# A change to a kernel

A Trainium2 kernel in raw Bass. Each change is traced through the code before it is run; then its result is given, and at the end why.

## The inputs

From the reference program:

~~~python
D_MODEL = 1024
BATCH = 1
SEQ = 256
DEPTH = 1
CHUNK = 64
Q_BLOCK = 128
SB_HEADS = 8
SB_HEAD_DIM = 64
SB_WIDTH = SB_HEADS * SB_HEAD_DIM
RW_HEADS = 8
RW_HEAD_DIM = 64
RW_WIDTH = RW_HEADS * RW_HEAD_DIM
W_LORA = 64
A_LORA = 64
G_LORA = 128
GN_EPS = RW_HEAD_DIM * 1e-5
N_BRANCH = 2
SB_COLS = 3 * SB_WIDTH
RW_COLS = 3 * RW_WIDTH + W_LORA + A_LORA + G_LORA
GATE_COLS = N_BRANCH * D_MODEL
IN_COLS = SB_COLS + RW_COLS + GATE_COLS
D_FF = ((8 * D_MODEL + 3 * 256 - 1) // (3 * 256)) * 256
RMS_EPS = 1e-6
MEM_LEN = 256
ATT_WIDTH = D_MODEL // 2
HEAD_DIM = 64
N_ATT_HEADS = ATT_WIDTH // HEAD_DIM
CONV_WIDTH = D_MODEL - ATT_WIDTH
CONV_K = 3
DILATED_PATTERNS = ((128, 1), (512, 4), (2048, 16))
N_MEM_HEADS = 4
MEM_HEAD_DIM = D_MODEL // N_MEM_HEADS
D_FF_2 = 4 * D_MODEL
NORM_EPS = 1e-6
NEG_INF = -1e30
IN_COLS_2 = 3 * ATT_WIDTH + 3 * CONV_WIDTH
_drawn_inputs = setup_inputs
def setup_inputs(seed=0):
    out = dict(first_inputs(seed))
    for name, value in second_inputs(seed + 1).items():
        if name != "x":
            out[name + "_2"] = value
    return out
def setup_inputs(seed=0):
    import zlib
    import numpy as np
    out = dict(_drawn_inputs(seed))
    spreads = {}
    factors = {'lnx_b': 4.558,
     'g_mix_2': 6.088,
     'g_attn_out_2': 8.0,
     'g_conv_out_2': 8.0,
     'g_xattn_2': 8.0,
     'g_mem_2': 8.0,
     'g_mlp_2': 7.439,
     'g_final_2': 2.725}
    for name, (base, spread) in spreads.items():
        noise = np.random.default_rng([zlib.crc32(name.encode()), seed]).standard_normal(out[name].shape)
        drawn = base * np.exp(spread * noise) if base else spread * noise
        out[name] = __import__('jax').numpy.asarray(drawn.astype(out[name].dtype))
    for name, factor in factors.items():
        out[name] = (out[name] * factor).astype(out[name].dtype)
    return out
~~~

## The kernel

This version passes the check below. Parts that the changes do not touch are left out, as marked.

~~~python
import concourse.bass as bass
from concourse import mybir
from contextlib import ExitStack
import numpy as np
P = 128
SEQ = 256
NT = SEQ // P
D = 1024
KD = D // P
HW = 512
NPAIR = HW // P
HD = 64
NH = HW // HD
CHUNK = 64
# ... lines 15 to 20 left out
MEM_HEADS = 4
RING = 3
# ... lines 23 to 39 left out
        at = sum(x.shape[1] for x in parts[kind])
# ... lines 41 to 70 left out
def block_kernel(nc, A, out, dbg=None):
# ... lines 72 to 79 left out
    with ctx:
        def at(name, kb, shape, dt=f32):
            return nc.alloc_sbuf_tensor_at(name, shape, dt, offset=BASE + int(kb * KB))
        sems = {}
        def sem(name):
            if name not in sems:
                sems[name] = ctx.enter_context(nc.semaphore(name))
            return sems[name]
# ... lines 88 to 99 left out
        W = 109
# ... lines 101 to 154 left out
        mh = at("mh", A0, [P, KD, SEQ], f32r)
        ml = at("ml", A0 + 8, [P, KD, SEQ], f32r)
        gmix = at("gmix", W + 38, [P, D])
        gffn = at("gffn", W + 42, [P, D])
        gfin = at("gfin", W + 46, [P, D])
        tmp = at("tmp", W + 16, [P, NT, D])
        junk = at("junk", W + 54, [P, D])
        dg_ = at("dg", W + 24, [P, NT, P])
        dg = {n: dg_ for n in ("n1", "n2", "n3", "n4", "n5")}
# ... lines 164 to 177 left out
        m2h = at("m2h", W + 28, [P, KD, SEQ], f32r)
        m2l = at("m2l", W + 36, [P, KD, SEQ], f32r)
        dz = at("dz", W + 50, [P, 2, 384])
        dp = at("dp", W + 53, [P, 2, 384])
        dq = at("dq", W + 56, [P, 2, 384])
        km = at("km", W + 59, [P, KD, SEQ])
        crs = at("crs", W + 67, [P, SEQ])
        ars = at("ars", W + 68, [P, SEQ])
        memhl = at("memhl", W + 71, [P, KD, 2, SEQ], f32r)
        memh, meml = memhl[:, :, 0], memhl[:, :, 1]
# ... lines 188 to 195 stand in the diff
        HALVES = ("p1", "p2", "fin")
        TURNED = ("n1", "mem", "n2", "n3", "n4", "n5")
        LATER = ("n1", "mem", "n2", "n3", "n4", "n5")
        EVENTS = {"sq": {n: 2 * NT if n in HALVES else NT for n in ORDER},
                  "sd": {n: 1 if n in LATER else NT for n in ORDER},
                  "x": {n: 2 * NT for n in ("n2", "n3", "n4", "n5", "fin")},
# ... lines 202 to 205 left out
        for n in ("T", "hi", "xT"):
            EVENTS[n] = {n: KD for n in TURNED}
# ... lines 208 to 211 left out
        PS = ctx.enter_context(nc.psum_tensor("PS", [P, 8 * 512], f32))
        def bank(b):
            return PS[:, b * 512:(b + 1) * 512]
        HALVED = {"qk": 4, "gate": 8, "km": 2, "qk2": 3, "fill": 16, "qm": 6}
# ... lines 216 to 229 left out
        def col(i, n=1):
            return small[:, i:i + n]
        EPS, GEPS = 0, 1
        NORM = {n: 2 + 6 * i for i, n in enumerate(["n1", "p1", "n2", "p2", "n3", "mem", "att", "n4", "n5", "fin"])}
        DMX, DL, DRL = 62, 78, 94
        SQ2 = 126
        MMX, MSUM = 110, 118
# ... lines 237 to 244 left out
        def rows_unit(w, k0, k, c0=0, n=D):
            units.append((lambda s: w[bass.ds(k0 * P + s, k * P), c0:c0 + n].rearrange("(k p) n -> p k n", p=P), n))
# ... lines 247 to 271 left out
        U_O2 = [rows_unit(A["w_out_2"], k, 2) for k in O2_TILE]
        U_QM = [cols_unit(A["w_q_mem_2"], 256 * c) for c in range(4)]
        U_OM = [rows_unit(A["w_o_mem_2"], 2 * i, 2) for i in range(4)]
# ... lines 275 to 304 left out
        def first(f):
# ... lines 306 to 362 left out
        def _(pe):
            def mm(o, l, r, start, stop, **kw):
                return nc.tensor.matmul(o, l, r, start=start, stop=stop, **kw)
# ... lines 366 to 372 left out
            def by_feature(u, hi, lo, b, st=None, between=None, later=0, amidst=None):
# ... lines 374 to 376 left out
                if st and u not in EARLY:
                    for k in range(kt):
                        pe.wait_ge(norm_sem(st, "hi"), nth(st, "hi", k + 1))
                        for f in range(n // P):
                            o = PS[:, b * 512 + f * SEQ:b * 512 + (f + 1) * SEQ]
                            fs = slice(f * P, (f + 1) * P)
                            mm(o, wh[:, k, fs], hi[:, k, :], k == 0 and f == 0, False, skip_group_check=True)
                            mm(o, wl[:, k, fs], hi[:, k, :], False, False, skip_group_check=True)
                        if between and k == 0:
                            between(k)
# ... lines 387 to 392 left out
                if u in EARLY:
                    w = EARLY[u]
                    for part in range(UNIT // w):
                        ks = range(part * w // n, (part + 1) * w // n)
                        if between:
                            between(part)
# ... lines 399 to 419 left out
                for f in range(n // P):
                    o = PS[:, b * 512 + f * SEQ:b * 512 + (f + 1) * SEQ]
                    for k in range(kt):
                        if amidst:
                            amidst(f, k)
                        fs = slice(f * P, (f + 1) * P)
                        mm(o, wh[:, k, fs], hi[:, k, :], k == 0, False)
                        mm(o, wh[:, k, fs], lo[:, k, :], False, False)
                        last = mm(o, wl[:, k, fs], hi[:, k, :], False, k == kt - 1)
                    if between and f < n // P - 1:
                        between(f)
                last.then_inc(sem("units_used"), 1)
            def by_feature_wide(u, both, banks, later=0, before=None, between=None, amidst=None, first=None):
                n = units[u][1]
                wh, wl = split(u, n, later)
                for f in range(2):
                    if before:
                        before(f)
                    fs = slice(f * P, (f + 1) * P)
                    o = bank(banks[f])
                    for k in range(KD):
                        if amidst:
                            amidst(f, k)
                        mm(o, wh[:, k, fs], both[:, k].rearrange("p a t -> p (a t)"), k == 0, False, skip_group_check=True)
                    for k in range(KD):
                        last = mm(o[:, 0:SEQ], wl[:, k, fs], both[:, k, 0], False, k == KD - 1, skip_group_check=True)
                    if f == 0:
                        if first:
                            last.then_inc(sem(first), 1)
# ... lines 449 to 455 stand in the diff
                nc_ = n // 512
                if end:
                    steps = [(k, t, c) for t in range(NT) for c in range(nc_) for k in range(kt)]
                else:
                    steps = [(k, t, c) for k in range(kt) for t in range(NT) for c in range(nc_)]
                for k, t, c in steps:
# ... lines 462 to 467 stand in the diff
                    if end and k == kt - 1 and (t, c) != (NT - 1, nc_ - 1):
                        last.then_inc(sem("part_done"), 1)
                        if between:
                            between(t, c)
                last.then_inc(sem("units_used"), 1)
# ... lines 473 to 478 left out
            def transpose_in(st, src, b, ready):
                for t in range(NT):
                    for f in range(KD):
# ... lines 482 to 486 left out
            def keys_around(st, u):
                def amidst(f, k):
                    if f == 1 and k in (0, 6):
                        for g in range(KD):
# ... lines 491 to 494 left out
            def early_rows(st):
                def between(t, c):
                    if (t, c) == (1, 0):
                        row_ready(st, 0, 0)
                        for g in (0, 1, 2, 3):
                            turn_in(st, xres, 0, g, alone)
                        row_ready(st, 0, 1)
                        for g in (4, 5, 6, 7):
                            turn_in(st, xres, 0, g, alone)
                return between
# ... lines 505 to 512 left out
            def scale_row(st, b):
                pe.wait_ge(norm_sem(st, "dg"), nth(st, "dg", 1))
                sts = ("mem", "n2") if st == "n2" else (st,)
                for n, s_ in enumerate(sts):
# ... lines 517 to 525 left out
            def first_rows(c):
                pe.wait_ge(sem(f"x_loaded{c}"), 16)
                for g in range(4 * c, 4 * c + 4):
                    for t in range(NT):
                        turn_in("n1", xres, t, g, first)
# ... lines 531 to 599 left out
            def pairs(l, r, done, b=2, crossed=False):
                for tt in range(NT):
                    for j in range(NPAIR):
                        for c in range(2):
                            ts = slice(tt * P + c * CHUNK, tt * P + (c + 1) * CHUNK)
# ... lines 605 to 720 left out
            for p_ in range(NPAIR):
# ... lines 722 to 730 left out
                last.then_inc(sem("logits"), 1)
# ... lines 732 to 752 left out
                last.then_inc(sem("pair_values"), 1)
# ... lines 754 to 864 left out
            for i, u in enumerate(U_O):
                pe.wait_ge(sem("merged"), i // 2 + 1)
                by_token(u, mh, ml, 2 * i, 4, i == 0, i == 3)
# ... lines 868 to 870 left out
            pe.wait_ge(norm_sem("mem", "xT"), nth("mem", "xT", KD))
            keys_around("n2", U_KM[0])
            def ffn(i, n=0):
                later = FF_STEP * n
                if i < FF_CHUNKS:
# ... lines 876 to 879 left out
                    else:
                        if i == 1:
                            pe.wait_ge(sem("summed"), halved("km", 1))
# ... lines 883 to 888 left out
                if i:
                    pe.wait_ge(sem("ff_h"), i + FF_BODY * n)
                    by_token(U_F["d", i - 1], fh[(i - 1) % 2], fl[(i - 1) % 2], 0, 4, i == 1, i == FF_CHUNKS, later)
# ... lines 892 to 899 left out
            for i, u in enumerate(U_QK2):
# ... lines 901 to 906 left out
                elif i == 3:
                    pe.wait_ge(sem("summed"), halved("km", 2))
                by_feature_wide(u, xhl, QK2_BANKS[i])
            pe.wait_ge(sem("summed"), halved("qk2", 1))
            by_token(U_V2[0], xh, xl, 0, 2, True, False)
            def dilated_logits(p_):
# ... lines 913 to 915 left out
                    pe.wait_ge(sem("logits_read"), NPAIR + p_)
                for e in range(2):
                    mm(PS[:, (4 + e) * 512:(4 + e) * 512 + P], q2[half(e), p_, 0:P], k2[half(e), p_, 0:P], True, True)
                for e in range(2):
# ... lines 920 to 935 stand in the diff
                for e in range(2):
                    last = mm(PS[half(e), o + P:o + SEQ], v2[:, 1, head(2 * p_ + e)], dq[:, e, SEQ:384], False, True, skip_group_check=True)
                last.then_inc(sem("pair_values"), 1)
            def dilated_fill(i):
                if i == 0:
                    pe.wait_ge(sem("summed"), halved("qk2", 3))
                by_feature_wide(FILL2[i], xhl if i < 6 else memhl, (0, 1), first="first_tile",
# ... lines 943 to 949 left out
            by_token(U_V2[1], xh, xl, 4, 2, False, True)
# ... lines 951 to 958 left out
            by_token(U_VM[0], memh, meml, 0, VM_BANKS, True, False)
            sum_rows(lambda j: an[:, j, :], 1, 2)
            by_token(U_VM[1], memh, meml, 2, VM_BANKS, False, False)
            by_token(U_VM[2], memh, meml, 4, VM_BANKS, False, False)
            sum_rows(lambda j: cv[:, 1, j, :], 2, 3)
            by_token(U_VM[3], memh, meml, 6, VM_BANKS, False, True)
            for i, u in enumerate(U_O2):
                pe.wait_ge(sem("half_xT"), NPAIR if i < 2 else 2 * NPAIR)
                if i == 0:
                    pe.wait_ge(sem("vm_ready"), 2)
                    pe.wait_ge(sem("c_sd"), 2)
                if i == 3:
                    pe.wait_ge(sem("vm_ready"), 4)
                by_token(u, m2h, m2l, O2_TILE[i], 0, i == 0, i == 3, 0, early_rows("n4") if i == 3 else None)
            late_rows("n4")
            def queries(i):
                by_feature_wide(U_QM[i], xhl, (0, 1), first="first_tile",
                                before=(lambda f: pe.wait_ge(sem("summed"), halved("qm", 2 * i - 3 + f))) if i > 1 else None)
            for i in range(2):
                if i == 0:
                    by_feature(U_QM[i], xh, xl, 2, "n4", lambda k: last_rows("n4"))
                    scale_row("n4", 3)
# ... lines 981 to 1017 stand in the diff
            logits(1)
# ... lines 1019 to 1034 stand in the diff
                if i < FF2_CHUNKS:
                    if i >= 2:
                        pe.wait_ge(sem("mlp_out"), i - 1 + FF2_BODY * n)
                    if i == 0:
                        by_feature(U_M["u", i], xh, xl, 2, "n5", lambda k: last_rows("n5"))
                        scale_row("n5", 3)
                    else:
                        by_feature_wide(U_M["u", i], xhl, MLP_BANKS[i % 2], later)
                if i:
                    pe.wait_ge(sem("mlp_h"), i + FF2_BODY * n)
                    by_token(U_M["d", i - 1], fh[(i - 1) % 2], fl[(i - 1) % 2], 0, 4, i == 1, i == FF2_CHUNKS, later)
# ... lines 1046 to 1068 left out
        def _(act):
            chain = [0]
            def A_(o, i, f, **kw):
                return nc.scalar.activation(o, i, f, **kw)
# ... lines 1073 to 1076 left out
            def second_halves(dst, banks):
                return A_(dst, tiles(banks)[:, :, 1], ACT.Copy)
            def hi(u, n=0, step=0):
                if u >= NU:
                    return
                act.wait_ge(raw_loaded[u % RING], 16 * (u // RING + 1) + 16 * (step // RING) * n)
                if u >= RING:
                    act.wait_ge(sem("units_used"), u - RING + 1 + step * n)
                A_(whi[u % RING][:], raw[u % RING][:], ACT.Copy).then_inc(sem("hi_done"), 1)
# ... lines 1086 to 1093 left out
            def deviation_halves(st, src, ready):
                c = NORM[st]
                for t in range(NT):
                    ready(t, 0)
                    A_(junk[:, 0:512], src(t, 0), ACT.Square, accum_out=col(c + t)).then_inc(norm_sem(st, "sq"), 1)
# ... lines 1099 to 1101 left out
                    A_(junk[:, 512:D], src(t, 1), ACT.Square, accum_out=col(c + 4 + t)).then_inc(norm_sem(st, "sq"), 1)
                    act.wait_ge(norm_sem(st, "sq"), nth(st, "sq", 2 * t + 2))
                    A_(col(c + 2 + t), col(c + 4 + t), ACT.Sqrt, scale=1.0 / D, bias=col(SQ2 + t)).then_inc(norm_sem(st, "sd"), 1)
            def squares(st, src, t):
                if t:
                    act.wait_ge(norm_sem(st, "sq"), nth(st, "sq", t))
                A_(junk[:], src, ACT.Square, accum_out=col(NORM[st] + t)).then_inc(norm_sem(st, "sq"), 1)
            def root(st):
                c = NORM[st]
                act.wait_ge(norm_sem(st, "sq"), nth(st, "sq", NT))
                A_(col(c + 2, NT), col(c, NT), ACT.Sqrt, scale=1.0 / D, bias=col(EPS)).then_inc(norm_sem(st, "sd"), 1)
            def row_out(st, dst, b, n=SEQ):
                act.wait_ge(norm_sem(st, "row"), nth(st, "row", 1))
                A_(dst, PS[:, b * 512:b * 512 + n], ACT.Copy).then_inc(norm_sem(st, "rs"), 1)
# ... lines 1116 to 1120 left out
                        .then_inc(norm_sem(st, "hi"), 1)
# ... lines 1122 to 1190 left out
            for t in range(NT):
                A_(sv[:, t, :], bank(2 + t), ACT.Copy, scale=col(NORM["n1"] + 4 + t)).then_inc(sem("sv_ready"), 1)
# ... lines 1193 to 1199 left out
            def values_tile(tt):
                act.wait_ge(sem("tok_T"), 2 + tt)
                A_(vt_[:, tt, :], bank(7), ACT.Copy).then_inc(sem("tok_ready"), 1)
# ... lines 1203 to 1210 left out
            for p_ in range(NPAIR):
                act.wait_ge(sem("logits"), p_ + 1)
# ... lines 1213 to 1222 left out
                A_(lfh[:], st2[:], ACT.Copy).then_inc(sem("sb_hi"), 1)
# ... lines 1224 to 1234 left out
                if p_:
                    act.wait_ge(sem("pair_values"), p_)
# ... lines 1237 to 1249 left out
            act.wait_ge(sem("pair_values"), NPAIR)
            for j in range(2):
                A_(sboh[:, 2 * j:2 * j + 2, :], bank(6 + j).rearrange("p (f t) -> p f t", f=2), ACT.Copy).then_inc(sem("sbo_hi"), 1)
# ... lines 1253 to 1259 left out
            def y_round(tt):
                act.wait_ge(sem("y_done"), tt + 1)
                A_(rwoh[:, :, tt * P:(tt + 1) * P], yc[:, :, tt * P:(tt + 1) * P], ACT.Copy).then_inc(sem("rwo_hi"), 1)
# ... lines 1263 to 1282 left out
            for i, u in enumerate(U_RO):
                act.wait_ge(sem("merge_sum"), i + 1)
                A_(mh[:, 4 * i:4 * i + 4, :], gates[:, 4 * i:4 * i + 4, :], ACT.Copy).then_inc(sem("merged_hi"), 1)
# ... lines 1286 to 1296 left out
            def post(st, base, u, b):
                deviation_halves(st, lambda t, c: bank(b + 2 * t + c), lambda t, c: part_ready(base, u, t, c))
            def pre(st, g, place, last_of, filler=0):
                act.wait_ge(norm_sem(st, "x"), nth(st, "x", 2))
                squares(st, xres[:, 0, :], 0)
                round_T(st, g, xh, 0, range(KD), place, last_of)
# ... lines 1303 to 1307 left out
                if filler:
                    act.wait_ge(sem("units_used"), U_KM[filler - 1] + 1)
                    second_halves(km[:, 2 * filler - 2:2 * filler, :], KM_BANKS).then_inc(sem("second"), 1)
# ... lines 1311 to 1314 left out
            def ffn(i, n=0):
# ... lines 1316 to 1335 left out
                A_(fh[i % 2][:].rearrange("p f t -> p (f t)"), fb[i % 2][:], ACT.Copy).then_inc(sem("ff_hi"), 1)
# ... lines 1337 to 1351 left out
            for i in range(1, 4):
                act.wait_ge(sem("units_used"), U_QK2[i] + 1)
                second_halves((q2, k2)[i // 2][:, 2 * (i % 2):2 * (i % 2) + 2, :], QK2_BANKS[i]).then_inc(sem("second"), 1)
                hi(U_QK2[i] + RING)
# ... lines 1356 to 1362 stand in the diff
                                  accum_out=col(DL + 4 * p_ + 2 * t + e))
                last.then_inc(sem("pair_weights"), 1)
            def fill_tile(i, f):
                return cv[:, i // 2, 2 * (i % 2) + f, :] if i < 6 else km[:, 2 * (i - 4) + f, :]
            def fill_second(i):
                for f in range(2):
# ... lines 1369 to 1372 left out
                    A_(fill_tile(i, f), bank(f)[:, SEQ:], ACT.Copy).then_inc(sem("second"), 1)
            dilated_exp(0)
            after(U_V2[1])
            for t in range(NT):
                A_(v2[:, t, :], bank(2 + t), ACT.Copy, scale=col(NORM["n3"] + 4 + t)).then_inc(sem("v2_ready"), 1)
# ... lines 1378 to 1391 stand in the diff
            def row_root(dst, n, b):
                act.wait_ge(sem("c_ss"), n)
                A_(dst[:], PS[:, b * 512:b * 512 + SEQ], ACT.Sqrt, scale=1.0 / HW, bias=col(EPS)).then_inc(sem("c_sd"), 1)
            def half_round(n, src):
                for j in range(NPAIR):
                    act.wait_ge(sem("half_n"), NPAIR * n + j + 1)
                    A_(m2h[:, NPAIR * n + j, :], src[:, j, :], ACT.Copy).then_inc(sem("half_hi"), 1)
            act.wait_ge(sem("pair_values"), NPAIR + NPAIR)
# ... lines 1400 to 1407 left out
            def values_evac(t):
                for c in range(2):
                    part_ready(PART_VM, U_VM[3], t, c)
                    A_(vm[:, t, c * 512:(c + 1) * 512], bank(VM_BANKS[2 * t + c]), ACT.Copy, scale=col(NORM["mem"] + 4 + t)) \
                        .then_inc(sem("vm_ready"), 1)
            values_evac(0)
            half_round(1, cv[:, 0])
            values_evac(1)
# ... lines 1416 to 1441 stand in the diff
            nc.scalar.preload_act_table_set("exp_and_others")
            def queries_second(i):
                for f in range(2):
                    if f:
                        act.wait_ge(sem("units_used"), U_QM[i] + 1)
# ... lines 1447 to 1468 stand in the diff
            for u in U_OM[:3]:
                hi(u + RING)
            pre("n5", "g_mlp_2", alone, alone_last)
            hi(U_OM[3] + RING)
            row_out("n5", rs, 3)
# ... lines 1474 to 1499 left out
            A_(xn[:, 1, 0:512], xn[:, 1, 0:512], ACT.Copy, scale=col(NORM["fin"] + 5)).then_inc(sem("result_act"), 1)
# ... lines 1501 to 1504 left out
        def _(dve):
# ... lines 1506 to 1511 left out
            def lo(u, n=0, step=0):
                if u >= NU:
                    return
                dve.wait_ge(sem("hi_done"), u + 1 + step * n)
                V.tensor_tensor(wlo[u % RING][:], raw[u % RING][:], whi[u % RING][:].bitcast(f32), ALU.subtract) \
                    .then_inc(sem("unit_split"), 1)
            def summed(dst, banks):
                return V.tensor_tensor(dst, tiles(banks)[:, :, 0], dst, ALU.add)
            def inverse(st):
                c = NORM[st]
                dve.wait_ge(norm_sem(st, "sd"), nth(st, "sd", 1))
                link(V.reciprocal(col(c + 4, NT), col(c + 2, NT)))
                for t in range(NT):
                    last = V.tensor_scalar(dg[st][:, t, :], C("ident"), col(c + 4 + t), None, ALU.mult)
# ... lines 1526 to 1528 left out
            def two(b):
                return bank(b).rearrange("p (f t) -> p f t", f=2)
            def rest_T(st, g, hi_, lo_, f0, fs, place, last_of):
                for f in fs:
                    dve.wait_ge(norm_sem(st, "hi"), nth(st, "hi", last_of(f) + 1))
                    b, c = place(f)
                    V.scalar_tensor_tensor(out=lo_[:, f0 + f, :], in0=PS[:, b * 512 + c * SEQ:b * 512 + (c + 1) * SEQ],
                                           scalar=par_col(g, f), in1=hi_[:, f0 + f, :].bitcast(f32),
                                           op0=ALU.mult, op1=ALU.subtract).then_inc(norm_sem(st, "xT"), 1)
            V.memset(col(EPS), 1e-6)
            V.memset(col(GEPS), HD * 1e-5).then_inc(sem("eps_set"), 1)
# ... lines 1540 to 1560 left out
            for i, u in enumerate(U_RW):
# ... lines 1562 to 1581 left out
                if i == 4:
# ... lines 1583 to 1587 left out
                    V.tensor_tensor(sg[:], cs[:], sg[:], ALU.subtract).then_inc(sem("cs"), 1)
# ... lines 1589 to 1672 left out
            def gate_unit(i):
# ... lines 1674 to 1681 left out
                if i % 2 == 0:
                    dve.wait_ge(sem("sb_hi"), i // 2 + 1)
                    dve.wait_ge(sem("sb_masked"), i // 2 + 1)
                    V.tensor_tensor(lfl[:], st2[:], lfh[:].bitcast(f32), ALU.subtract).then_inc(sem("sb_lf"), 1)
# ... lines 1686 to 1745 left out
            def y_rest(tt):
                dve.wait_ge(sem("rwo_hi"), tt + 1)
                t = slice(tt * P, (tt + 1) * P)
                V.tensor_tensor(rwol[:, :, t], yc[:, :, t], rwoh[:, :, t].bitcast(f32), ALU.subtract).then_inc(sem("rwo"), 1)
# ... lines 1750 to 1752 left out
            for j in range(2):
                dve.wait_ge(sem("sbo_hi"), j + 1)
                V.tensor_tensor(sbol[:, 2 * j:2 * j + 2, :], bank(6 + j).rearrange("p (f t) -> p f t", f=2),
                                sboh[:, 2 * j:2 * j + 2, :].bitcast(f32), ALU.subtract).then_inc(sem("sb_evac"), 2)
# ... lines 1757 to 1780 left out
            for i, u in enumerate(U_RO):
# ... lines 1782 to 1785 left out
                V.tensor_tensor(ml[:, 4 * i:4 * i + 4, :], gates[:, 4 * i:4 * i + 4, :], mh[:, 4 * i:4 * i + 4, :].bitcast(f32),
                                ALU.subtract).then_inc(sem("merged"), 1)
# ... lines 1788 to 1798 left out
            def post(st, gain, loaded, b, then):
# ... lines 1800 to 1802 left out
                for t in range(NT):
                    for c in range(2):
                        h = slice(512 * c, 512 * c + 512)
                        dve.wait_ge(norm_sem(st, "sq"), nth(st, "sq", 2 * t + c + 1))
                        V.tensor_tensor(tmp[:, t, h], bank(b + 2 * t + c), gain[:, h], ALU.mult).then_inc(norm_sem(st, "y"), 1)
# ... lines 1808 to 1821 left out
            def residual(base, u, b, then):
                for t in range(NT):
                    for c in range(2):
                        h = slice(512 * c, 512 * c + 512)
                        part_ready(base, u, t, c)
                        V.tensor_tensor(xres[:, t, h], xres[:, t, h], bank(b + 2 * t + c), ALU.add).then_inc(norm_sem(then, "x"), 1)
                        if then != "fin" and (t, c) in ((0, 1), (1, 0)):
                            lo_piece(u - 1 + RING, 512 * t, 512 * t + 512)
            def key_sum(j):
                dve.wait_ge(sem("second"), halved("km", j + 1))
                summed(km[:, 2 * j:2 * j + 2, :], KM_BANKS).then_inc(sem("summed"), 1)
# ... lines 1833 to 1852 left out
            def key_scale(j):
                dve.wait_ge(sem("summed"), halved("km", j + 1))
                link(V.tensor_tensor(km[:, 2 * j:2 * j + 2, :], km[:, 2 * j:2 * j + 2, :], spread(rs_mem), ALU.mult))
            dve.wait_ge(norm_sem("n2", "rs"), nth("n2", "rs", 1))
            def ffn(i, n=0):
# ... lines 1858 to 1879 left out
                V.tensor_tensor(fl[i % 2][:].rearrange("p f t -> p (f t)"), fb[i % 2][:],
                                fh[i % 2][:].rearrange("p f t -> p (f t)").bitcast(f32), ALU.subtract).then_inc(sem("ff_h"), 1)
# ... lines 1882 to 1895 left out
            for i, u in enumerate(U_QK2):
# ... lines 1897 to 1906 left out
            def fill_evac(i, f):
                dst = cv[:, i // 2, 2 * (i % 2) + f, :] if i < 6 else km[:, 2 * (i - 4) + f, :]
                dve.wait_ge(sem("second"), halved("fill", 2 * i + f + 1))
                V.tensor_tensor(dst, bank(f)[:, 0:SEQ], dst, ALU.add).then_inc(sem("summed"), 1)
# ... lines 1911 to 1914 left out
            def dilated_max(p_):
                z = PS[:, 4 * 512:6 * 512].rearrange("p (e n) -> p e n", e=2)[:, :, 0:384]
                dve.wait_ge(sem("logits"), NPAIR + p_ + 1)
                if p_:
                    dve.wait_ge(sem("pair_weights"), NPAIR + p_)
                V.scalar_tensor_tensor(out=dz[:], in0=z, scalar=HD ** -0.5, in1=C("dil").unsqueeze(1).broadcast_to([P, 2, 384]),
                                       op0=ALU.mult, op1=ALU.add).then_inc(sem("logits_read"), 1)
# ... lines 1922 to 1935 stand in the diff
            for p_ in range(NPAIR):
                if p_:
                    dilated_max(p_)
                    dilated_weights(p_)
                fill_evac(2 * p_, 0)
# ... lines 1941 to 1965 left out
            def half_rest(n, src):
                for j in range(NPAIR):
                    dve.wait_ge(sem("half_hi"), NPAIR * n + j + 1)
                    V.tensor_tensor(m2l[:, NPAIR * n + j, :], src[:, j, :], m2h[:, NPAIR * n + j, :].bitcast(f32), ALU.subtract) \
# ... lines 1970 to 1974 left out
            lo(U_VM[0] + RING)
            half_rest(0, an)
            lo(U_VM[1] + RING)
            half_norm(1, crs, "g_conv_out_2", lambda j: cv[:, 0, j, :], cv[:, 0])
# ... lines 1979 to 1986 stand in the diff
                if i == 0:
                    dve.wait_ge(sem("units_used"), U_QM[i] + 1)
                    V.tensor_tensor(qm[:, 0:2, :], two(2), spread(rs), ALU.mult).then_inc(sem("qm_evac"), 1)
                    return
                for f in range(2):
                    dst = qm[:, 2 * i + f, :]
                    dve.wait_ge(sem("second"), halved("qm", 2 * i + f - 1))
                    V.tensor_tensor(dst, bank(f)[:, 0:SEQ], dst, ALU.add).then_inc(sem("summed"), 1)
                    dve.wait_ge(sem("summed"), halved("qm", 2 * i + f - 1))
                    last = V.tensor_tensor(dst, dst, rs, ALU.mult)
# ... lines 1997 to 2034 stand in the diff
                lo(u + RING)
            residual(PART_OM, U_OM[3], 0, "n5")
            pre("n5", "g_mlp_2", alone, alone_last, U_OM[3])
            dve.wait_ge(norm_sem("n5", "rs"), nth("n5", "rs", 1))
            def mlp(i, n=0):
# ... lines 2040 to 2055 left out
                V.tensor_tensor(fl[i % 2][:].rearrange("p f t -> p (f t)"), fb[i % 2][:],
                                fh[i % 2][:].rearrange("p f t -> p (f t)").bitcast(f32), ALU.subtract).then_inc(sem("mlp_h"), 1)
# ... lines 2058 to 2070 left out
            for t in range(NT):
                dve.wait_ge(norm_sem("fin", "sd"), nth("fin", "sd", t + 1))
                last = V.reciprocal(col(c + 4 + t), col(c + 2 + t))
# ... lines 2074 to 2078 left out
                for h in (slice(0, 512), slice(512, D))[t:]:
                    V.scalar_tensor_tensor(out=xn[:, t, h], in0=xres[:, t, h], scalar=col(c + 4 + t), in1=gfin[:, h],
# ... lines 2081 to 2084 left out
def kernel(**inputs):
# ... lines 2086 to 2095 left out
    for name, a in given.items():
        arrays[f"in_{name}_dram"] = a
        A[name] = nc.dram_tensor(f"in_{name}_dram", a.shape, _mybir.dt.from_np(a.dtype), kind="ExternalInput").ap()
# ... lines 2099 to 2102 left out
~~~

## The check

Each version is built for the chip and then run in the instruction-level simulator with its race detector on. The run must end, and the outputs must be finite and agree with the reference within bounds. A version can fail by a data race, a semaphore race, a deadlock, NaN or inf, wrong values, a read of memory that it has not written, or a refusal by the build. The simulator fills memory that was never written with NaN and refuses most reads of bytes that still belong to an earlier tile.

## Change 1, to the kernel above

~~~diff
--- before.py
+++ after.py
@@ -188,8 +188,15 @@
         mem = at("mem", W + 87, [P, NT, D])
         vm = at("vm", W + 87, [P, NT, D])
         qm = at("qm", W, [P, KD, SEQ])
+        kmh = at("kmh", W + 79, [P, KD, SEQ], f32r)
+        kml = at("kml", W + 59, [P, KD, SEQ], f32r)
+        vmh = at("vmh", W + 44, [P, NT, D], f32r)
+        vml = at("vml", W + 87, [P, NT, D], f32r)
+        qmh = at("qmh", W + 28, [P, KD, SEQ], f32r)
+        qml = at("qml", W + 36, [P, KD, SEQ], f32r)
+        mql = [at(f"mql{i}", W + 52 + 2 * i, [P, NT, SEQ], f32r) for i in range(2)]
         mp = [at(f"mp{i}", W + 8 + 4 * i, [P, NT, SEQ]) for i in range(2)]
-        mq = [at(f"mq{i}", W + 10 + 4 * i, [P, NT, SEQ]) for i in range(2)]
+        mqh = [at(f"mqh{i}", W + 10 + 4 * i, [P, NT, SEQ], f32r) for i in range(2)]
         omh = at("omh", W + 16, [P, KD, SEQ], f32r)
         oml = at("oml", W + 24, [P, KD, SEQ], f32r)
         ORDER = ["n1", "mem", "p1", "n2", "p2", "n3", "n4", "n5", "fin"]
@@ -449,7 +456,7 @@
                         if between:
                             between()
                 last.then_inc(sem("units_used"), 1)
-            def by_token(u, hi, lo, k0, b, first, end, later=0, between=None):
+            def by_token(u, hi, lo, k0, b, first, end, later=0, between=None, second_tile=None):
                 n = units[u][1]
                 kt = UNIT // n
                 wh, wl = split(u, n, later)
@@ -462,6 +469,8 @@
                     ts = slice(t * P, (t + 1) * P)
                     o = bank(b[t * nc_ + c] if isinstance(b, tuple) else b + t * nc_ + c)
                     ns = slice(c * 512, (c + 1) * 512)
+                    if second_tile and t == 1 and k == 0 and c == 0:
+                        second_tile()
                     mm(o, hi[:, k0 + k, ts], wh[:, k, ns], first and k == 0, False)
                     mm(o, hi[:, k0 + k, ts], wl[:, k, ns], False, False)
                     last = mm(o, lo[:, k0 + k, ts], wh[:, k, ns], False, end and k == kt - 1)
@@ -920,16 +929,16 @@
                     last = mm(PS[:, (4 + e) * 512 + P:(4 + e) * 512 + 384], q2[half(e), p_, P:SEQ], k2[half(e), p_, :], True, True)
                 last.then_inc(sem("logits"), 1)
             def dilated_turn(p_):
-                pe.wait_ge(sem("d_w"), p_ + 1)
+                pe.wait_ge(sem("weights_scaled"), p_ + 1)
                 if p_ == 0:
                     pe.wait_ge(sem("v2_ready"), 2)
                 for e in range(2):
                     for c in range(3):
                         o = (2 + e) * 512 + c * P
                         last = nc.tensor.transpose(PS[:, o:o + P], dp[:, e, c * P:(c + 1) * P], C("ident"))
-                last.then_inc(sem("d_T"), 1)
+                last.then_inc(sem("weights_T"), 1)
             def dilated_values(p_):
-                pe.wait_ge(sem("d_q"), p_ + 1)
+                pe.wait_ge(sem("weights_out"), p_ + 1)
                 o = (6 + p_ // 2) * 512 + p_ % 2 * SEQ
                 for e in range(2):
                     mm(PS[half(e), o:o + SEQ], v2[:, 0, head(2 * p_ + e)], dq[:, e, 0:SEQ], True, False, skip_group_check=True)
@@ -981,37 +990,44 @@
                 else:
                     queries(i)
             def logits(h):
-                pe.wait_ge(sem("qm_evac"), h + 1)
+                pe.wait_ge(sem("qm_split"), h + 1)
+                if h == 0:
+                    pe.wait_ge(sem("kv_split"), 2)
                 if h >= 2:
                     pe.wait_ge(sem("m_exp"), 2 * (h - 1))
                 for t in range(NT):
+                    o = PS[:, (2 + h % 2) * 512 + t * SEQ:(2 + h % 2) * 512 + (t + 1) * SEQ]
+                    ts = slice(t * P, (t + 1) * P)
                     for e in range(2):
-                        last = mm(PS[:, (2 + h % 2) * 512 + t * SEQ:(2 + h % 2) * 512 + (t + 1) * SEQ],
-                                  qm[:, 2 * h + e, t * P:(t + 1) * P], km[:, 2 * h + e, :], e == 0, e == 1)
-                last.then_inc(sem("m_z"), 1)
+                        mm(o, qmh[:, 2 * h + e, ts], kmh[:, 2 * h + e, :], e == 0, False)
+                        mm(o, qmh[:, 2 * h + e, ts], kml[:, 2 * h + e, :], False, False)
+                        last = mm(o, qml[:, 2 * h + e, ts], kmh[:, 2 * h + e, :], False, e == 1)
+                last.then_inc(sem("logits"), 1)
             def weights_T(h):
-                pe.wait_ge(sem("m_p"), h + 1)
+                pe.wait_ge(sem("weights_scaled"), NPAIR + h + 1)
                 if h >= 2:
                     pe.wait_ge(sem("m_q"), h - 1)
                 for mt in range(NT):
                     for t in range(NT):
                         b = (4 + h % 2) * 512 + mt * SEQ + t * P
                         last = nc.tensor.transpose(PS[:, b:b + P], mp[h % 2][:, t, mt * P:(mt + 1) * P], C("ident"))
-                last.then_inc(sem("m_T"), 1)
+                last.then_inc(sem("weights_T"), 1)
             def outputs(h):
                 pe.wait_ge(sem("m_q"), h + 1)
                 if h >= 2:
                     pe.wait_ge(sem("om"), 2 * (h - 1))
                 for e in range(2):
+                    o = PS[:, (6 + h % 2) * 512 + e * SEQ:(6 + h % 2) * 512 + (e + 1) * SEQ]
+                    fs = slice((2 * h + e) * P, (2 * h + e + 1) * P)
                     for mt in range(NT):
-                        last = mm(PS[:, (6 + h % 2) * 512 + e * SEQ:(6 + h % 2) * 512 + (e + 1) * SEQ],
-                                  vm[:, mt, (2 * h + e) * P:(2 * h + e + 1) * P], mq[h % 2][:, mt, :], mt == 0, mt == 1)
-                last.then_inc(sem("m_o"), 1)
+                        mm(o, vmh[:, mt, fs], mqh[h % 2][:, mt, :], mt == 0, False)
+                        mm(o, vmh[:, mt, fs], mql[h % 2][:, mt, :], False, False)
+                        last = mm(o, vml[:, mt, fs], mqh[h % 2][:, mt, :], False, mt == 1)
+                last.then_inc(sem("pair_values"), 1)
             def memory_out(i):
-                if i == 0:
-                    pe.wait_ge(sem("m_exp"), 2 * MEM_HEADS)
                 pe.wait_ge(sem("om"), 2 * (i + 1))
-                by_token(U_OM[i], omh, oml, 2 * i, 0, i == 0, i == 3, 0, early_rows("n5") if i == 3 else None)
+                by_token(U_OM[i], omh, oml, 2 * i, 0, i == 0, i == 3, 0, early_rows("n5") if i == 3 else None,
+                         (lambda: pe.wait_ge(sem("m_exp"), 2 * MEM_HEADS)) if i == 0 else None)
             logits(0)
             queries(2)
             weights_T(0)
@@ -1019,16 +1035,17 @@
             queries(3)
             weights_T(1)
             logits(2)
-            logits(3)
             outputs(0)
             outputs(1)
+            logits(3)
             weights_T(2)
+            memory_out(0)
             weights_T(3)
-            memory_out(0)
             outputs(2)
+            memory_out(1)
             outputs(3)
-            for i in range(1, MEM_HEADS):
-                memory_out(i)
+            memory_out(2)
+            memory_out(3)
             late_rows("n5")
             def mlp(i, n=0):
                 later = FF2_STEP * n
@@ -1356,7 +1373,7 @@
             hi(U_V2[0] + RING)
             nc.scalar.preload_act_table_set("exp_and_others")
             def dilated_exp(p_):
-                act.wait_ge(sem("d_max"), p_ + 1)
+                act.wait_ge(sem("row_max"), p_ + 1)
                 for t, r in enumerate((slice(0, P), slice(P, 384))):
                     for e in range(2):
                         last = A_(dp[:, e, r], dz[:, e, r], ACT.Exp, bias=col(DMX + 4 * p_ + 2 * t + e),
@@ -1378,14 +1395,14 @@
             for p_ in range(NPAIR):
                 if p_:
                     hi(FILL2[2 * p_ - 1] + RING)
-                    act.wait_ge(sem("d_T"), p_)
+                    act.wait_ge(sem("weights_T"), p_)
                     dilated_exp(p_)
                 fill_second(2 * p_)
                 hi(FILL2[2 * p_] + RING)
-                act.wait_ge(sem("d_T"), p_ + 1)
+                act.wait_ge(sem("weights_T"), p_ + 1)
                 if p_:
                     act.wait_ge(sem("pair_values"), NPAIR + p_)
-                A_(dq[:], PS[:, 2 * 512:4 * 512].rearrange("p (e n) -> p e n", e=2)[:, :, 0:384], ACT.Copy).then_inc(sem("d_q"), 1)
+                A_(dq[:], PS[:, 2 * 512:4 * 512].rearrange("p (e n) -> p e n", e=2)[:, :, 0:384], ACT.Copy).then_inc(sem("weights_out"), 1)
                 fill_second(2 * p_ + 1)
             hi(FILL2[NH - 1] + RING)
             nc.scalar.preload_act_table_set("sqrt_and_others")
@@ -1416,26 +1433,31 @@
             hi(U_VM[2] + RING)
             hi(U_VM[3] + RING)
             nc.scalar.preload_act_table_set("sqrt_and_others")
-            for u in U_O2[:3]:
+            for i, u in enumerate(U_O2[:3]):
                 hi(u + RING)
+                if i == 0:
+                    act.wait_ge(sem("vm_ready"), 4)
+                    A_(vmh[:], vm[:], ACT.Copy).then_inc(sem("kv_hi"), 1)
+                elif i == 1:
+                    A_(kmh[:], km[:], ACT.Copy).then_inc(sem("kv_hi"), 1)
             pre("n4", "g_xattn_2", alone, alone_last)
             hi(U_O2[3] + RING)
             row_out("n4", rs, 3)
             def exponents(h):
-                act.wait_ge(sem("m_max"), h + 1)
+                act.wait_ge(sem("row_max"), NPAIR + h + 1)
                 if h >= 2:
-                    act.wait_ge(sem("m_T"), h - 1)
+                    act.wait_ge(sem("weights_T"), NPAIR + h - 1)
                 for t in range(NT):
                     A_(mp[h % 2][:, t, :], PS[:, (2 + h % 2) * 512 + t * SEQ:(2 + h % 2) * 512 + (t + 1) * SEQ], ACT.Exp,
                        bias=col(MMX + 2 * h + t), scale=256 ** -0.5, accum_out=col(MSUM + 2 * h + t)) \
                         .then_inc(sem("m_exp"), 1)
             def weights_evac(h):
-                act.wait_ge(sem("m_T"), h + 1)
+                act.wait_ge(sem("weights_T"), NPAIR + h + 1)
                 if h >= 2:
-                    act.wait_ge(sem("m_o"), h - 1)
-                A_(mq[h % 2][:].rearrange("p m t -> p (m t)"), bank(4 + h % 2), ACT.Copy).then_inc(sem("m_q"), 1)
+                    act.wait_ge(sem("pair_values"), 2 * NPAIR + h - 1)
+                A_(mqh[h % 2][:].rearrange("p m t -> p (m t)"), bank(4 + h % 2), ACT.Copy).then_inc(sem("weights_out"), 1)
             def outputs_hi(h):
-                act.wait_ge(sem("m_o"), h + 1)
+                act.wait_ge(sem("pair_values"), 2 * NPAIR + h + 1)
                 A_(omh[:, 2 * h:2 * h + 2, :], bank(6 + h % 2).rearrange("p (e t) -> p e t", e=2), ACT.Copy) \
                     .then_inc(sem("om_hi"), 1)
             hi(U_QM[0] + RING)
@@ -1447,22 +1469,29 @@
                     else:
                         act.wait_ge(sem("first_tile"), 8 + i)
                     A_(qm[:, 2 * i + f, :], bank(f)[:, SEQ:], ACT.Copy).then_inc(sem("second"), 1)
+            def queries_hi(i):
+                act.wait_ge(sem("qm_evac"), i + 1)
+                A_(qmh[:, 2 * i:2 * i + 2, :], qm[:, 2 * i:2 * i + 2, :], ACT.Copy).then_inc(sem("qm_hi"), 1)
+            queries_hi(0)
             queries_second(1)
+            queries_hi(1)
             exponents(0)
             hi(U_QM[1] + RING)
             queries_second(2)
             weights_evac(0)
+            queries_hi(2)
             exponents(1)
             hi(U_QM[2] + RING)
             queries_second(3)
             weights_evac(1)
+            queries_hi(3)
             exponents(2)
-            exponents(3)
             outputs_hi(0)
             outputs_hi(1)
+            exponents(3)
             weights_evac(2)
+            hi(U_QM[3] + RING)
             weights_evac(3)
-            hi(U_QM[3] + RING)
             nc.scalar.preload_act_table_set("sqrt_and_others")
             outputs_hi(2)
             outputs_hi(3)
@@ -1922,14 +1951,14 @@
                 dve.wait_ge(sem("logits_read"), NPAIR + p_ + 1)
                 for t, r in enumerate((slice(0, P), slice(P, 384))):
                     last = V.tensor_reduce(out=col(DMX + 4 * p_ + 2 * t, 2), in_=dz[:, :, r], axis=AX.X, op=ALU.max, negate=True)
-                last.then_inc(sem("d_max"), 1)
+                last.then_inc(sem("row_max"), 1)
             def dilated_weights(p_):
                 dve.wait_ge(sem("pair_weights"), NPAIR + p_ + 1)
                 link(V.reciprocal(col(DRL + 4 * p_, 4), col(DL + 4 * p_, 4)))
                 for t, r in enumerate((slice(0, P), slice(P, 384))):
                     for e in range(2):
                         last = V.tensor_scalar(dp[:, e, r], dp[:, e, r], col(DRL + 4 * p_ + 2 * t + e), None, ALU.mult)
-                last.then_inc(sem("d_w"), 1)
+                last.then_inc(sem("weights_scaled"), 1)
             dilated_max(0)
             dilated_weights(0)
             lo(U_V2[1] + RING)
@@ -1979,8 +2008,12 @@
             half_rest(1, cv[:, 0])
             lo(U_VM[2] + RING)
             lo(U_VM[3] + RING)
-            for u in U_O2[:2]:
-                lo(u + RING)
+            lo(U_O2[0] + RING)
+            dve.wait_ge(sem("kv_hi"), 1)
+            V.tensor_tensor(vml[:], vm[:], vmh[:].bitcast(f32), ALU.subtract).then_inc(sem("kv_split"), 1)
+            lo(U_O2[1] + RING)
+            dve.wait_ge(sem("kv_hi"), 2)
+            V.tensor_tensor(kml[:], km[:], kmh[:].bitcast(f32), ALU.subtract).then_inc(sem("kv_split"), 1)
             residual(PART_O2, U_O2[3], 0, "n4")
             pre("n4", "g_xattn_2", alone, alone_last, U_O2[3])
             def mem_queries(i):
@@ -1997,38 +2030,56 @@
                 last.then_inc(sem("qm_evac"), 1)
             dve.wait_ge(norm_sem("n4", "rs"), nth("n4", "rs", 1))
             def head_max(h):
-                dve.wait_ge(sem("m_z"), h + 1)
+                dve.wait_ge(sem("logits"), 2 * NPAIR + h + 1)
                 link(V.tensor_reduce(out=col(MMX + 2 * h, 2), in_=bank(2 + h % 2).rearrange("p (t m) -> p t m", t=2), axis=AX.X,
                                      op=ALU.max, negate=True))
-                V.tensor_scalar(col(MMX + 2 * h, 2), col(MMX + 2 * h, 2), 256 ** -0.5, None, ALU.mult).then_inc(sem("m_max"), 1)
+                V.tensor_scalar(col(MMX + 2 * h, 2), col(MMX + 2 * h, 2), 256 ** -0.5, None, ALU.mult).then_inc(sem("row_max"), 1)
             def head_weights(h):
                 dve.wait_ge(sem("m_exp"), 2 * h + 2)
                 link(V.reciprocal(col(MSUM + 2 * h, 2), col(MSUM + 2 * h, 2)))
                 for t in range(NT):
                     last = V.tensor_scalar(mp[h % 2][:, t, :], mp[h % 2][:, t, :], col(MSUM + 2 * h + t), None, ALU.mult)
-                last.then_inc(sem("m_p"), 1)
+                last.then_inc(sem("weights_scaled"), 1)
             def outputs_rest(h):
                 dve.wait_ge(sem("om_hi"), h + 1)
                 V.tensor_tensor(oml[:, 2 * h:2 * h + 2, :], bank(6 + h % 2).rearrange("p (e t) -> p e t", e=2),
                                 omh[:, 2 * h:2 * h + 2, :].bitcast(f32), ALU.subtract).then_inc(sem("om"), 2)
+            def queries_rest(i):
+                qs = slice(2 * i, 2 * i + 2)
+                dve.wait_ge(sem("qm_hi"), i + 1)
+                V.tensor_tensor(qml[:, qs, :], qm[:, qs, :], qmh[:, qs, :].bitcast(f32), ALU.subtract).then_inc(sem("qm_split"), 1)
+            def weights_rest(h):
+                dve.wait_ge(sem("weights_out"), NPAIR + h + 1)
+                if h >= 2:
+                    dve.wait_ge(sem("pair_values"), 2 * NPAIR + h - 1)
+                V.tensor_tensor(mql[h % 2][:].rearrange("p m t -> p (m t)"), bank(4 + h % 2),
+                                mqh[h % 2][:].rearrange("p m t -> p (m t)").bitcast(f32), ALU.subtract).then_inc(sem("m_q"), 1)
             mem_queries(0)
             lo(U_QM[0] + RING)
+            queries_rest(0)
             mem_queries(1)
             head_max(0)
+            queries_rest(1)
             head_weights(0)
             lo(U_QM[1] + RING)
             mem_queries(2)
             head_max(1)
+            queries_rest(2)
             head_weights(1)
+            weights_rest(0)
             lo(U_QM[2] + RING)
             mem_queries(3)
+            weights_rest(1)
+            queries_rest(3)
             head_max(2)
-            head_max(3)
             head_weights(2)
-            head_weights(3)
             outputs_rest(0)
             outputs_rest(1)
+            head_max(3)
+            head_weights(3)
+            weights_rest(2)
             lo(U_QM[3] + RING)
+            weights_rest(3)
             outputs_rest(2)
             outputs_rest(3)
             for u in U_OM[:2]:
~~~

### Trace

1. Hunks in order.
- Buffers: kmh W+79..87, kml W+59..67 (on km), vmh W+44..52, vml W+87..95 (on vm), qmh W+28..36, qml W+36..44, mql0/1 W+52..54 and 54..56. mq becomes mqh, f32r.
- by_token gains a hook before (k 0, t 1, c 0).
- PE: dilated semaphores renamed; logits and outputs use three products; `logits`, `weights_T` and `pair_values` are shared; order changed.
- ACT: kv copies, queries_hi, new order, new counts.
- DVE: kv_split, queries_rest, weights_rest; `m_q` moves from ACT to DVE.

2. Shared counts. NPAIR = 4.
- `logits` has 4 increments from the first phase and 4 from dilated_logits, so head h completes at 9+h. head_max waits `2 * NPAIR + h + 1`, which is 9 for h=0 and 12 for h=3.
- `pair_values` likewise starts at 8; weights_evac(2) waits 9, which is outputs(0).
- `row_max`, `weights_scaled`, `weights_T` and `weights_out` start at 4 after the dilated loop. exponents(2) waits weights_T 5, the transposes of head 0 out of mp[0].
- Each name has one incrementing engine in the printed lines. Whether unprinted code also uses them is not visible.

3. Are km and vm final when ACT copies them? `act.wait_ge(sem("vm_ready"), 4)` covers all four vm parts. For km, ACT has run `half_round(1, cv[:, 0])`, waiting half_n up to 8 from DVE's half_norm(1). The DVE code printed after that call writes no km before kml, so earlier sums and scalings are behind it on a FIFO engine. kmh covers the upper half of memhl; `hi(U_O2[1] + RING)` has waited for U_O2[1] to be used, later than U_VM[3]. The memhl reads are finished.

4. In-place residuals. vml lies exactly on vm and kml on km. DVE waits kv_hi 1 and 2 before them; same shape, same address, element by element. `pe.wait_ge(sem("kv_split"), 2)` in logits(0) precedes every PE read of kmh, kml, vmh and vml.

5. Does vmh destroy something live? It covers gffn's last 2 KiB, gfin at W+46..50, and dz's first 2 KiB. dz's last readers, dilated_max(3) and dilated_exp(3), are far behind. gffn serves the first block's post. gfin is read at the very end (`in1=gfin[:, h]`), so its load must land after the last vmh read, outputs(3). The load stands in left-out lines. The old layout left W+44..50 untouched by m2l and dz, which makes this a real risk, but no printed line places the load early. It stays open.

6. qmh and qml replace m2h and m2l. queries_hi(0) waits qm_evac 1, produced after the n4 residual, which needed U_O2[3]'s parts. PE has finished m2h and m2l. mql1 shares junk's first 2 KiB: ACT's n4 squares precede weights_evac(1), whose weights_out DVE awaits. The n5 squares wait for x, which needs parts of memory_out(3), itself after outputs(3).

7. oml spans W+24..32 and qmh W+28..36, so oml heads 2 and 3 lie on qmh heads 0 and 1. Could outputs_rest(2) overwrite qmh head 0 before logits(0) reads it? It waits om_hi 3, which needs pair_values 11 from outputs(2), issued on PE after logits(0) and logits(1). The Trainium skill's TensorE page states that MATMULs complete in program order. DVE's reads of qmh for heads 0 and 1 gave qm_split 1 and 2, which PE awaited in logits(0) and logits(1), so the same chain covers them. Closed.

8. PSUM, banks 0..3. memory_out(0) waits om 2, from outputs_rest(0), which DVE issues after mem_queries(3), the last reader of banks 0 and 1; that in turn waited for ACT's `second`. Its non-end order is (0,0,0), (0,0,1), then (0,1,0), where second_tile waits m_exp 8 before bank 2 is touched. That covers exponents(3), and head_max(3) before it. logits(2) waits m_exp 2 and logits(3) waits 4, covering the earlier use of their banks.

9. PSUM, banks 4..7. weights_rest(h) reads bank 4+h%2 after weights_evac(h), by weights_out 5+h. weights_T(2) waits m_q 1, now the DVE read, so ACT's and DVE's reads are both over. outputs(2) waits om 2. mqh[0] and mql[0] are rewritten only after pair_values 9, outputs(0). No bank is shared by two engines unordered.

10. Deadlock walk, first heads. DVE mem_queries(0) gives qm_evac 1, ACT qm_hi 1, DVE qm_split 1, PE logits(0). ACT queries_second(1) allows mem_queries(1), then head_max(0), exponents(0), head_weights(0), weights_T(0). PE queries(2) needs the sums from mem_queries(1), present. logits(1) needs qm_split 2 from queries_rest(1), ahead of head_weights(0). ACT evacuates head 0, then queries_hi(2); DVE waits for the latter only after mem_queries(2) and head_max(1). Nothing loops.

11. Middle and end. queries(3), weights_evac(1), mem_queries(3), weights_rest(1), queries_hi(3) and queries_rest(3) free logits(2) and outputs(0), outputs(1). outputs_hi(0), (1) and outputs_rest(0), (1) need only those. logits(3) needs qm_split 4 and m_exp 4; head_max(3) and exponents(3) follow. weights_T(2) needs weights_scaled 7, already given by head_weights(2). memory_out(0) gets m_exp 8 from exponents(3). weights_T(3), weights_evac(3), weights_rest(3) and outputs(2) follow; memory_out(1) needs om 4. `hi(U_QM[3] + RING)`, unit U_OM[2], is split before weights_rest(3), so memory_out(2) does not wait on itself. memory_out(3)'s unit U_OM[0]+RING follows outputs_hi(3), which needs only outputs(3), ahead on PE. No cycle.

12. Arithmetic and legality. Three products hh, hl, lh form each sum, with start on the first alone and stop on the last. In one bank, t=0 or e=0 is complete before the other half's start clears the bits; the PSUM page says clearing bits keeps data. weights_rest has one PSUM tensor input. f32r operands are written through f32r tiles. The K dimension is 128 in each.

13. Forecast. Counts, banks and order close. The riskiest new access is vmh over gfin, whose load is not printed; if it were early, the result would be finite wrong values. Among printed lines the riskiest is oml over qmh, closed by `act.wait_ge(sem("pair_values"), 2 * NPAIR + h + 1)`. A pass is the likelier end.

Verdict before the run: it passes the check (chance of passing: 66 in 100).

### Result

The version read memory that it had not written, or went out of bounds.

~~~text
RuntimeError: Attempt to read data for sbuf tensor gfin_123 (id: 80) accessed memory that's potentially conflicting with
  - vmh_158 (line 82, 
~~~

## Trying a fix

Step 5 left this open. The message names `gfin_123` as read and `vmh_158` as conflicting, then is cut: W+46..50 lies inside W+44..52, so `gfin` was likely loaded before ACT's copy. `vmh` needs other room; `memhl`'s dead lower half, W+71..79, leaves the load alone.

~~~diff
--- before.py
+++ after.py
@@ -191,5 +191,5 @@
         kmh = at("kmh", W + 79, [P, KD, SEQ], f32r)
         kml = at("kml", W + 59, [P, KD, SEQ], f32r)
-        vmh = at("vmh", W + 44, [P, NT, D], f32r)
+        vmh = at("vmh", W + 71, [P, NT, D], f32r)
         vml = at("vml", W + 87, [P, NT, D], f32r)
         qmh = at("qmh", W + 28, [P, KD, SEQ], f32r)
~~~

`vmh` now fills W+71..79, clear of `gfin` and just below `kmh` at W+79. ACT writes it after `vm_ready` 4, whose last part follows the last use of `memhl` in U_VM[3]. No count or product changes, and the top address stays the same. The remaining risk is an unprinted buffer in W+71..79 that is live before outputs(3), or a later fault that the stopped run hid; both look less likely than a pass. Chance of passing: 83 in 100.

The patched version passed the check.

The run confirms that `vmh` at W+71..79 clears the refusal and that the results agree with the reference; the patched version was not run on a chip. The patch cures the overlap and gives up no part of the change and no overlap of work. That `gfin` was loaded before ACT's copy stays a guess at left-out lines, as does the absence of an unprinted live buffer in W+71..79, though the pass supports it. The printed lines show no other place to mend.

## Why change 1 failed

The deciding rule is the check's own: most reads of bytes that now belong to another tensor are refused. Before the change, no printed tensor used in the second block touched W+46..50, so `gfin` needed no order against ACT, PE or DVE work there; its place alone protected it until `in1=gfin[:, h]`.

A chip would be harmed too (not run): both names address the same SBUF bytes, so, if the gain was loaded before the copy, the final gain would be high parts of memory values.

The trace in hindsight. Step 5 found the overlap and the late reader, then left the order of the load open because "no printed line places the load early". A pass needed a load ordered after the last PE read of vmh in outputs(3). The diff adds PE, ACT and DVE waits for the new tensors, but no hunk makes a gfin load wait for that read. An early load is overwritten, and a late one would need an order that the change does not supply. The new long-lived write had nothing printed to close it, so the forecast of a pass rested on a favourable guess.

Step 13 also misjudged the symptom. It expected finite wrong values from an early load, while the stated check refuses most reads of bytes held by another tensor. The patched version passed with vmh moved and nothing else changed, which bears out that the open item was the fault, and that the oml over qmh overlap, ranked riskiest among printed lines, did no harm in that run.

To carry over. When a change puts a new buffer at a fixed offset, list every named tensor in its byte range and its last reader. Where that last reader comes before the new buffer's first write, the write must be ordered after it. Where it comes later, the old tensor must be written again before that read and after the new buffer's uses that precede the read; without such an order the overlap is a fault.
